# A change to a kernel

A Trainium2 kernel in Tile for eight cores. Each change is traced through the code before it is run; then its result is given, and at the end why.

## The inputs

From the reference program:

~~~python
D_MODEL = 2048
BATCH = 1
SEQ = 512
DEPTH = 1
PLE_DIM = 256
HEAD_DIM = 128
ATTN_HEADS = 8
RET_HEADS = 8
ATTN_WIDTH = ATTN_HEADS * HEAD_DIM
RET_WIDTH = RET_HEADS * HEAD_DIM
MIX_WIDTH = ATTN_WIDTH + RET_WIDTH
IN_COLS = 3 * ATTN_WIDTH + 4 * RET_WIDTH
D_FF = -(-(8 * D_MODEL) // (3 * 256)) * 256
MOBA_BLOCK = 256
MOBA_TOPK = 3
MOBA_Q_CHUNK = 32
RET_CHUNK = 128
ROPE_THETA = 10000.0
RMS_EPS = 1e-6
NEG_INF = -1e30
kernel_name = "hymba_moba_retnet_hybrid_layer"
_drawn_inputs = setup_float32
def setup_float32(seed: int = 0) -> dict:
    key = jax.random.key(0)
    ks = jax.random.split(key, 20)
    f32 = jnp.float32
    nrm = lambda k, shape, fan: jax.random.normal(k, shape, f32) * (fan ** -0.5)
    gain = lambda k, shape: 1.0 + 0.05 * jax.random.normal(k, shape, f32)
    return {
        "x": jax.random.normal(ks[0], (BATCH, SEQ, D_MODEL), f32),
        "p": jax.random.normal(ks[1], (DEPTH, BATCH, SEQ, PLE_DIM), f32),
        "g_mix": gain(ks[2], (DEPTH, D_MODEL)),
        "w_in": nrm(ks[3], (DEPTH, D_MODEL, IN_COLS), D_MODEL),
        "q_norm": gain(ks[4], (DEPTH, HEAD_DIM)),
        "k_norm": gain(ks[5], (DEPTH, HEAD_DIM)),
        "g_ret": gain(ks[6], (DEPTH, RET_WIDTH)),
        "w_o": nrm(ks[7], (DEPTH, MIX_WIDTH, D_MODEL), MIX_WIDTH),
        "g_ffn": gain(ks[8], (DEPTH, D_MODEL)),
        "w_gate": nrm(ks[9], (DEPTH, D_MODEL, D_FF), D_MODEL),
        "w_up": nrm(ks[10], (DEPTH, D_MODEL, D_FF), D_MODEL),
        "w_down": nrm(ks[11], (DEPTH, D_FF, D_MODEL), D_FF),
        "g_ple": gain(ks[12], (DEPTH, D_MODEL)),
        "w_ple_gate": nrm(ks[13], (DEPTH, D_MODEL, D_MODEL), D_MODEL),
        "b_ple_gate": 0.01 * jax.random.normal(ks[14], (DEPTH, D_MODEL), f32),
        "w_ple_proj": nrm(ks[15], (DEPTH, PLE_DIM, D_MODEL), PLE_DIM),
    }
def setup_float32(seed=0):
    import zlib
    import numpy as np
    out = dict(_drawn_inputs(seed))
    spreads = {}
    factors = {'q_norm': 8.0, 'k_norm': 8.0, 'g_ret': 2.746, 'g_ple': 23.881, 'b_ple_gate': 200.0}
    for name, (base, spread) in spreads.items():
        noise = np.random.default_rng([zlib.crc32(name.encode()), seed]).standard_normal(out[name].shape)
        drawn = base * np.exp(spread * noise) if base else spread * noise
        out[name] = __import__('jax').numpy.asarray(drawn.astype(out[name].dtype))
    for name, factor in factors.items():
        out[name] = (out[name] * factor).astype(out[name].dtype)
    return out
def setup_inputs():
    return {k: jnp.asarray(v).astype(jnp.bfloat16) for k, v in setup_float32(0).items()}
~~~

## The kernel

This version passes the check below.

~~~python
import numpy as np
from concourse import bass, mybir
GROUPS = [list(range(8))]
ALL = ("core_a", "core_b", "hbm")
BF = mybir.dt.bfloat16
F32 = mybir.dt.float32
ACT = mybir.ActivationFunctionType
ALU = mybir.AluOpType
AXX = mybir.AxisListType.X
P = 128
NT = 4
EPS = 1e-6
NEG = -1e30
def input_shard_spec():
    return {
        "x": (None, None, ALL),
        "g_mix": (None, ALL),
        "w_o": (None, None, ALL),
        "w_gate": (None, None, ALL),
        "w_up": (None, None, ALL),
        "w_down": (None, ALL, None),
        "w_ple_gate": (None, None, ALL),
        "w_ple_proj": (None, None, ALL),
        "g_ffn": (None, ALL),
        "g_ple": (None, ALL),
        "b_ple_gate": (None, ALL),
        "g_ret": (None, ALL),
    }
def _rope_tables():
    pos = np.arange(512, dtype=np.float32)
    fa = np.power(np.float32(10000.0), -np.arange(0, 128, 2, dtype=np.float32) / np.float32(128))
    fr = np.power(np.float32(10000.0), -np.linspace(0.0, 1.0, 64, dtype=np.float32))
    out = []
    for f in (fa, fr):
        ang = (pos[:, None] * f[None, :].astype(np.float32)).astype(np.float32)
        out += [np.cos(ang), np.sin(ang), -np.sin(ang)]
    tab = np.stack(out, axis=1).astype(np.float32)
    return np.ascontiguousarray(tab.reshape(NT, P, 6 * 64).transpose(1, 0, 2).reshape(P, -1))
def _decay_tables():
    h = np.arange(8, dtype=np.float32)
    lg = np.log(1.0 - np.power(2.0, -5.0 - h)).astype(np.float64)
    m = np.arange(P)[:, None]
    c = np.arange(P)[None, :]
    tab = np.zeros((8, P, NT, P), np.float64)
    for j in range(NT):
        rel = (c - m + P * (3 - j)).astype(np.float64)
        for i in range(8):
            tab[i, :, j, :] = np.where(rel >= 0, np.exp(lg[i] * np.maximum(rel, 0.0)), 0.0)
    return np.ascontiguousarray((tab * 128.0**-0.5).astype(np.float32).reshape(8 * P, NT * P))
def _consts():
    q = np.arange(P)
    mask = np.where(q[None, :] > q[:, None], np.float32(NEG), np.float32(0.0))
    return np.concatenate([np.eye(P, dtype=np.float32), mask], axis=1).astype(mybir.dt.np(BF))
def kernel(tc, ins, outs):
    nc = tc.nc
    v, s, pe, sp = nc.vector, nc.scalar, nc.tensor, nc.sync
    out = outs[0][0]
    x = ins["x"][0]
    rope_d = nc.inline_tensor(_rope_tables(), name="rope_tab")
    decay_d = nc.inline_tensor(_decay_tables(), name="decay_tab")
    const_d = nc.inline_tensor(_consts(), name="const_tab")
    from contextlib import ExitStack
    with ExitStack() as es:
        wp = es.enter_context(tc.sbuf_pool(name="weights", bufs=1))
        wsh = es.enter_context(tc.sbuf_pool(name="wshared", bufs=16))
        cp = es.enter_context(tc.sbuf_pool(name="consts", bufs=1))
        w1 = es.enter_context(tc.sbuf_pool(name="work1", bufs=1))
        wk = es.enter_context(tc.sbuf_pool(name="work", bufs=2))
        bg = es.enter_context(tc.sbuf_pool(name="big", bufs=10))
        ps = es.enter_context(tc.psum_pool(name="psum", bufs=8))
        def big(shape, dt=BF):
            return bg.tile(shape, dt, name="big", tag="big")
        def bank(dt=F32):
            return ps.tile([P, 512 if dt == F32 else 1024], dt, name="bank", tag="bank")
        order = [("x", 0), ("x", 2), ("mix", 0), ("x1", 0), ("mix", 1), ("x1", 1), ("rs", 0),
                 ("mix", 2), ("x2", 0), ("x1", 2), ("rs", 1), ("mix", 3), ("o", 0), ("x2", 1), ("x1", 3), ("rs", 2),
                 ("o", 1), ("x2", 2), ("aa", 0), ("aa", 1), ("x2", 3), ("o", 2), ("o", 3)]
        opened = []
        def open_next():
            kind, t = order[0]
            if kind == "rs":
                return
            dst = [big([P, 8, {"o": 256, "mix": 256, "aa": 128}.get(kind, 258)]) for _ in range(2 if kind == "x" else 1)]
            cm = tc.collective(replica_groups=GROUPS, shared_outs=[d_[:] for d_ in dst], sems=1)
            opened.append((cm, cm.__enter__(), dst))
        def gather(kind, t, *srcs):
            assert order.pop(0) == (kind, t)
            cm, cc, dst = opened.pop()
            (recv,) = cc.sems
            how = {"rearrange": "R p S f -> S p R f"} if kind == "aa" else {"repeat": "R p f -> S p R f"}
            inc = sum(cc.remote_dma_broadcast_einops(d_[:], src, remote_sem=recv, **how) for d_, src in zip(dst, srcs))
            cc.wait_inc(recv, inc, acquire=[d_[:] for d_ in dst])
            cm.__exit__(None, None, None)
            if order:
                open_next()
            return dst if len(dst) > 1 else dst[0]
        def reduce_scatter(t, dst, src):
            assert order.pop(0) == ("rs", t)
            with tc.collective(replica_groups=GROUPS, shared_outs=[dst], shared_ins=[src], sems=1) as cc:
                (recv,) = cc.sems
                inc = cc.remote_dma_broadcast_einops(dst, src, remote_sem=recv, reduce="R p S n -> S p n", op=ALU.add)
                cc.wait_inc(recv, inc, acquire=[dst], acquire_for_writing=[src])
            open_next()
        xown = cp.tile([P, NT, 256], BF, name="xown")
        sp.dma_start(out=xown[:], in_=x.rearrange("(t p) c -> p t c", p=P))
        cst = cp.tile([P, 2, P], BF, name="cst")
        s.dma_start(out=cst[:].rearrange("p a b -> p (a b)"), in_=const_d[:, :])
        gv = cp.tile([8, P], BF, name="gv")
        gvm = cp.tile([2, P], BF, name="gvm")
        s.dma_start(out=gvm[:], in_=ins["g_mix"][0].rearrange("(k p) -> k p", p=P))
        warm_in = cp.tile([P, 1], F32, name="warm_in")
        v.memset(warm_in[:], 0.0)
        s.activation(warm_in[:], warm_in[:], ACT.Square)
        qkg = cp.tile([P, 2, P], BF, name="qkg")
        bple = cp.tile([P, 256], BF, name="bple")
        win = [wsh.tile([P, 7, P], BF, name="wsh", tag="wsh") for k in range(16)]
        wv = ins["w_in"][0].rearrange("(k p) (s c) -> k p s c", p=P, s=7)
        pid = sp.partition_id()
        win_dma = []
        SYNC = mybir.DependencyInfo(mybir.DependencyClass.Sync, mybir.DependencyReason.DATA)
        for k in range(16):
            i = sp.dma_start(out=win[k][:], in_=wv[k, :, :, bass.ds(pid * P, P)])
            i = getattr(i, "ins", i)
            if k >= 3:
                tc.add_manual_dep(i, win_dma[k - 3].name, SYNC, reason="pace the bulk loads")
            win_dma.append(i)
            if k == 8:
                for r, n in enumerate(("g_ffn", "g_ple")):
                    sp.dma_start(out=gv[2 * r : 2 * r + 2, :], in_=ins[n][0].rearrange("(k p) -> k p", p=P))
                sp.dma_start(out=gv[4:5, :], in_=ins["g_ret"][:, :])
                sp.dma_start(out=qkg[:, 0, :], in_=ins["q_norm"][0].partition_broadcast(P))
                sp.dma_start(out=qkg[:, 1, :], in_=ins["k_norm"][0].partition_broadcast(P))
                sp.dma_start(out=bple[:], in_=ins["b_ple_gate"][0].partition_broadcast(P))
        rope = cp.tile([P, NT, 2, 3, 64], F32, name="rope")
        rope2 = rope[:].rearrange("p t a b f -> p (t a b f)")
        sp.dma_start(out=rope2[:, 0:384], in_=rope_d[:, 0:384])
        decay = cp.tile([P, NT, P], F32, name="decay")
        sp.dma_start(out=decay[:].rearrange("p a c -> p (a c)"), in_=decay_d[bass.ds(pid * P, P), :])
        sp.dma_start(out=rope2[:, 384:1536], in_=rope_d[:, 384:1536])
        paced = []
        def load(dst, src):
            i = sp.dma_start(out=dst, in_=src)
            i = getattr(i, "ins", i)
            if len(paced) >= 5:
                tc.add_manual_dep(i, paced[-5].name, SYNC,
                                  reason="pace the bulk loads")
            paced.append(i)
        wo = [wp.tile([P, 4, 256], BF, name=f"wo{i}") for i in range(4)]
        wov = ins["w_o"][0].rearrange("(k p) c -> p k c", p=P)
        for i in range(4):
            load(wo[i][:], wov[:, 4 * i : 4 * i + 4, :])
        wgu = [wp.tile([P, 2, 704], BF, name=f"wgu{k}") for k in range(16)]
        for a, n in enumerate(("w_gate", "w_up")):
            for k in range(16):
                load(wgu[k][:, a, :], ins[n][0][k * P : (k + 1) * P, :])
        wtl = [wp.tile([P, P], BF, name=f"wtl{k}") for k in range(16)]
        def build_tail():
            for k in range(16):
                nc.gpsimd.tensor_copy(wtl[k][:].rearrange("p (a b) -> p a b", a=2), wgu[k][:, :, 640:704])
        wd = {}
        wd5 = [wp.tile([P, 1024], BF, name=f"wd5_{g}") for g in range(2)]
        for g in range(2):
            nc.gpsimd.memset(wd5[g][64:128, :], 0.0)
        def load_late():
            for k in range(6):
                n = P if k < 5 else 64
                for g in range(2):
                    w = wd5[g] if k == 5 else wsh.tile([P, 1024], BF, name="wsh", tag="wsh")
                    wd[k, g] = w
                    load(w[0:n, :], ins["w_down"][0][k * P : k * P + n, g * 1024 : (g + 1) * 1024])
            for i in range(4):
                w = wsh.tile([P, 4, 256], BF, name="wsh", tag="wsh")
                wpg.append(w)
                load(w[:], wpv[:, 4 * i : 4 * i + 4, :])
            load(pin[:], ins["p"][0, 0].rearrange("(t p) c -> p t c", p=P))
            load(wpj[:], ins["w_ple_proj"][0].rearrange("(k p) c -> p k c", p=P))
        pin = cp.tile([P, NT, 256], BF, name="pin")
        wpj = wp.tile([P, 2, 256], BF, name="wpj")
        wpg = []
        wpv = ins["w_ple_gate"][0].rearrange("(k p) c -> p k c", p=P)
        idb = cst[:, 0, :]
        msk = cst[:, 1, :]
        mcol = cp.tile([P, 1], BF, name="mcol")
        v.memset(mcol[:], 1.0 / 2048.0)
        onb = cp.tile([P, P], BF, name="onb")
        v.memset(onb[:], 1.0)
        gT = cp.tile([P, 7], F32, name="gT")
        gmix, gffn, gple, gret = gT[:, 0:2], gT[:, 2:4], gT[:, 4:6], gT[:, 6:7]
        def gains(lo, n, src):
            gp = bank(BF)
            pe.transpose(gp[:, 0:n], src[0:n, :], idb[0:n, 0:n])
            v.tensor_copy(gT[:, lo : lo + n], gp[:, 0:n])
        gains(0, 2, gvm)
        idf = cp.tile([P, P], F32, name="idf")
        ms = cp.tile([P, NT], F32, name="ms")
        rx = cp.tile([P, NT], F32, name="rx")
        rxd = cp.tile([P, NT], F32, name="rxd")
        rxh = cp.tile([P, NT], F32, name="rxh")
        hT = {}
        I32 = mybir.dt.int32
        def rsqrt(o, i):
            n = i.shape[1]
            h = wk.tile([P, 4], F32, name="nwh")
            y = wk.tile([P, 4], F32, name="nwy")
            y2 = wk.tile([P, 4], F32, name="nwz")
            for c in range(n):
                cc = slice(c, c + 1)
                v.tensor_scalar(h[:, cc], i[:, cc], EPS, -0.5, ALU.add, ALU.mult)
            for c in range(n):
                cc = slice(c, c + 1)
                v.tensor_scalar(y[:, cc].bitcast(I32), h[:, cc].bitcast(I32), 1, -1, ALU.logical_shift_right, ALU.bitwise_xor)
            for c in range(n):
                cc = slice(c, c + 1)
                v.tensor_scalar(y[:, cc].bitcast(I32), y[:, cc].bitcast(I32), float(0x9EF759E0), None, ALU.add)
            for it in range(2):
                for c in range(n):
                    cc = slice(c, c + 1)
                    v.scalar_tensor_tensor(y2[:, cc], y[:, cc], h[:, cc], y[:, cc], ALU.mult, ALU.mult)
                for c in range(n):
                    cc = slice(c, c + 1)
                    v.scalar_tensor_tensor((o if it == 1 else y)[:, cc], y2[:, cc], 1.5, y[:, cc], ALU.add, ALU.mult)
        def stage_x(t0, after=None):
            pays = []
            for t in (t0, t0 + 1):
                pay = wk.tile([P, 258], BF, name="pay0")
                jk = wk.tile([P, 256], BF, name="jk0")
                tp = bank(BF)
                for b in range(2):
                    pe.transpose(tp[:, b * P : (b + 1) * P], xown[:, t, b * P : (b + 1) * P], idb)
                s.activation(jk[:], xown[:, t, :], ACT.Square, scale=2048.0**-0.5, accum_out=ms[:, t : t + 1])
                for b in range(2):
                    v.tensor_scalar(pay[:, b * P : (b + 1) * P], tp[:, b * P : (b + 1) * P], gmix[:, b : b + 1], None, ALU.mult)
                pays.append(pay)
            for t, pay in zip((t0, t0 + 1), pays):
                i = v.tensor_copy(pay[:, 256:257], ms[:, t : t + 1])
                if after is not None:
                    tc.add_manual_dep(getattr(i, "ins", i), after.name, SYNC, reason="this exchange behind the loads that come first")
                v.tensor_tensor(pay[:, 257:258], ms[:, t : t + 1], pay[:, 256:257], ALU.subtract)
            hT[t0], hT[t0 + 1] = gather("x", t0, *[pay[:] for pay in pays])
        def stat_x(t):
            m = wk.tile([P, 1], F32, name="mx")
            v.tensor_reduce(m[:], hT[t][:, :, 256:258], mybir.AxisListType.XY, ALU.add)
            rsqrt(rx[:, t : t + 1], m[:])
            v.tensor_scalar(rxd[:, t : t + 1], rx[:, t : t + 1], 128.0**-0.5, None, ALU.mult)
            v.tensor_scalar(rxh[:, t : t + 1], rx[:, t : t + 1], 0.5, None, ALU.mult)
        za, zb = {}, {}
        def stage_a(ts):
            for t in ts:
                za[t], zb[t] = bank(), bank()
            for k in range(16):
                st, sp_ = k == 0, k == 15
                for t in ts:
                    w = win[k]
                    hk = hT[t][:, k // 2, (k % 2) * P : (k % 2 + 1) * P]
                    pe.matmul(za[t][:, 0:512], hk, w[:, 0:4, :], start=st, stop=sp_)
                    pe.matmul(zb[t][:, 0:384], hk, w[:, 4:7, :], start=st, stop=sp_)
                yield
        qkT = [cp.tile([P, 4, P], BF, name=f"qkT{t}") for t in range(NT)]
        vv = [cp.tile([P, 2, P], BF, name=f"vv{t}") for t in range(NT)]
        mixall = {}
        def stage_b(t):
            A, B = za[t], zb[t]
            n = t + 1
            r1 = rx[:, t : t + 1]
            m2 = wk.tile([P, 2], F32, name="m2")
            jk = wk.tile([P, 2, P], BF, name="jk")
            for h in range(2):
                s.activation(jk[:, h, :], A[:, h * P : (h + 1) * P], ACT.Square,
                             scale=rxd[:, t : t + 1], accum_out=m2[:, h : h + 1])
            rs2 = wk.tile([P, 2], F32, name="rs2")
            zr_s = w1.tile([P, 2, P], F32, name="zr_s")
            s.activation(zr_s[:, 0, :], A[:, 384:512], ACT.Copy, scale=r1)
            s.activation(zr_s[:, 1, :], B[:, 0:128], ACT.Copy, scale=r1)
            s.activation(vv[t][:, 1, :], B[:, 128:256], ACT.Copy, scale=r1)
            zg = wk.tile([P, P], F32, name="zg")
            s.activation(zg[:], B[:, 256:384], ACT.Copy, scale=rxh[:, t : t + 1])
            sl = wk.tile([P, P], F32, name="sl")
            s.activation(sl[:], zg[:], ACT.Tanh)
            s.activation(vv[t][:, 0, :], A[:, 256:384], ACT.Copy, scale=r1)
            rsqrt(rs2[:], m2[:])
            sqk = wk.tile([P, 2], F32, name="sqk")
            v.tensor_scalar(sqk[:], rs2[:], r1, None, ALU.mult)
            qk = wk.tile([P, 4, P], BF, name="qk")
            def rope_mul(kind, z_, e):
                zz = z_[:].rearrange("p h (a f) -> p h a f", a=2)
                m_ = w1.tile([P, 2, 2, 64], F32, name=f"mb{kind}")
                e.tensor_tensor(m_[:, :, 0, :], zz[:, :, 1, :], rope[:, t, kind, 2, :].unsqueeze(1).to_broadcast([P, 2, 64]), ALU.mult)
                e.tensor_tensor(m_[:, :, 1, :], zz[:, :, 0, :], rope[:, t, kind, 1, :].unsqueeze(1).to_broadcast([P, 2, 64]), ALU.mult)
                cc = rope[:, t, kind, 0, :].unsqueeze(1).to_broadcast([P, 4, 64])
                z4 = z_[:].rearrange("p h (a f) -> p (h a) f", a=2)
                e.tensor_tensor(z4, z4, cc, ALU.mult)
                e.tensor_tensor(qk[:, 2 * kind : 2 * kind + 2, :].rearrange("p h f -> p (h f)"),
                                z_[:].rearrange("p h f -> p (h f)"), m_[:].rearrange("p h a f -> p (h a f)"), ALU.add)
            rope_mul(1, zr_s, nc.gpsimd)
            yield
            za_s = w1.tile([P, 2, P], F32, name="za_s")
            for h in range(2):
                v.scalar_tensor_tensor(za_s[:, h, :], A[:, h * P : (h + 1) * P], sqk[:, h : h + 1], qkg[:, h, :], ALU.mult, ALU.mult)
            rope_mul(0, za_s, v)
            yield
            tp = bank(BF)
            for h in range(4):
                pe.transpose(tp[:, h * P : (h + 1) * P], qk[:, h, :], idb)
            v.tensor_copy(qkT[t][:].rearrange("p a b -> p (a b)"), tp[:, 0:512])
            yield
            R = bank()
            for j in range(n):
                pe.matmul(R[:, j * P : (j + 1) * P], qkT[j][:, 3, :], qkT[t][:, 2, :], start=True, stop=True)
            S = bank()
            for j in range(n):
                pe.matmul(S[:, j * P : (j + 1) * P], qkT[t][:, 0, :], qkT[j][:, 1, :], start=True, stop=j < t)
            pe.matmul(S[:, t * P : n * P], idb, msk, start=False, stop=True)
            pr = wk.tile([P, 512], BF, name="pr")
            v.tensor_tensor(pr[:, 0 : n * P], R[:, 0 : n * P],
                            decay[:, NT - n :, :].rearrange("p a b -> p (a b)"), ALU.mult)
            nm = wk.tile([P, 2], F32, name="nm")
            v.tensor_reduce(nm[:, 0:1], S[:, 0 : n * P], AXX, ALU.max, negate=True)
            v.tensor_scalar(nm[:, 1:2], nm[:, 0:1], 128.0**-0.5, None, ALU.mult)
            pf = w1.tile([P, 512], F32, name="pf")
            l = wk.tile([P, 2], F32, name="l")
            s.activation(pf[:, 0 : n * P], S[:, 0 : n * P], ACT.Exp, bias=nm[:, 1:2],
                         scale=128.0**-0.5, accum_out=l[:, 0:1])
            yield
            rr = bank()
            for j in range(n):
                pe.matmul(rr[:, 0:P], pr[:, j * P : (j + 1) * P], vv[j][:, 1, :], start=j == 0, stop=j == t)
            mr = wk.tile([P, 2], F32, name="mr")
            s.activation(jk[:, 0, :], rr[:, 0:P], ACT.Square, scale=128.0**-0.5, accum_out=mr[:, 0:1])
            v.reciprocal(l[:, 1:2], l[:, 0:1])
            pb = wk.tile([P, 512], BF, name="pb")
            v.tensor_scalar(pb[:, 0 : n * P], pf[:, 0 : n * P], l[:, 1:2], None, ALU.mult)
            yield
            pt = bank(BF)
            for j in range(n):
                pe.transpose(pt[:, j * P : (j + 1) * P], pb[:, j * P : (j + 1) * P], idb)
            pts = wk.tile([P, 512], BF, name="pts")
            s.copy(pts[:, 0 : n * P], pt[:, 0 : n * P])
            v.scalar_tensor_tensor(sl[:], sl[:], 1.0, zg[:], ALU.add, ALU.mult)
            rsqrt(mr[:, 1:2], mr[:, 0:1])
            ro = wk.tile([P, P], BF, name="ro")
            v.scalar_tensor_tensor(ro[:], rr[:, 0:P], mr[:, 1:2], sl[:], ALU.mult, ALU.mult)
            yield
            aT = bank()
            for j in range(n):
                pe.matmul(aT[:, 0:P], vv[j][:, 0, :], pts[:, j * P : (j + 1) * P], start=j == 0, stop=j == t)
            rT = bank(BF)
            pe.transpose(rT[:, 0:P], ro[:], idb)
            mix = wk.tile([P, 2, P], BF, name="mix")
            v.tensor_copy(mix[:, 0, :], aT[:, 0:P])
            v.tensor_scalar(mix[:, 1, :], rT[:, 0:P], gret, None, ALU.mult)
            mixall[t] = gather("mix", t, mix[:].rearrange("p a b -> p (a b)"))
        def stat_rows(t, sq, pay):
            st = bank()
            for b in range(2):
                pe.matmul(st[:, 0:1], sq[:, b, :], mcol[:], start=b == 0, stop=b == 1)
            v.tensor_copy(pay[:, 256:257], st[:, 0:1])
            v.tensor_tensor(pay[:, 257:258], st[:, 0:1], pay[:, 256:257], ALU.subtract)
        def token_scale(recv, name):
            m = wk.tile([P, 2], F32, name=name + "m")
            mh = wk.tile([P, 1], F32, name=name + "h")
            ml = wk.tile([P, 1], F32, name=name + "l")
            mb16 = wk.tile([P, 1], BF, name=name + "b")
            v.tensor_reduce(m[:, 0:1], recv[:, :, 256:258], mybir.AxisListType.XY, ALU.add)
            rsqrt(m[:, 1:2], m[:, 0:1])
            v.tensor_copy(mb16[:], m[:, 1:2])
            v.tensor_copy(mh[:], mb16[:])
            v.tensor_tensor(ml[:], m[:, 1:2], mh[:], ALU.subtract)
            dg = wk.tile([P, 2, P], BF, name=name + "g")
            v.tensor_scalar(dg[:, 0, :], idb, mh[:], None, ALU.mult)
            v.tensor_scalar(dg[:, 1, :], idb, ml[:], None, ALU.mult)
            def spread():
                rb = bank()
                for i in range(2):
                    pe.matmul(rb[:, 0:P], onb[:], dg[:, i, :], start=i == 0, stop=i == 1)
                o = wk.tile([P, P], F32, name=name + "d")
                v.tensor_copy(o[:], rb[:, 0:P])
                return o
            return spread
        x1o, x1all, rb2s, x2o, x2all = {}, {}, {}, {}, {}
        def stage_c(t):
            pay = wk.tile([P, 258], BF, name="pay2")
            sq = wk.tile([P, 2, P], BF, name="sq")
            xo = cp.tile([P, 256], F32, name=f"x1o{t}")
            x1o[t] = xo
            xcs = []
            for b in range(2):
                xc = bank()
                xcs.append(xc)
                cs = slice(b * P, (b + 1) * P)
                pe.matmul(xc[:, 0:P], xown[:, t, cs], idb, start=True, stop=False)
                for h in range(2):
                    for R in range(8):
                        k = h * 8 + R
                        pe.matmul(xc[:, 0:P], wo[k // 4][:, k % 4, cs], mixall[t][:, R, h * P : (h + 1) * P],
                                  start=False, stop=k == 15)
                s.activation(sq[:, b, :], xc[:, 0:P], ACT.Square)
                v.tensor_scalar(pay[:, cs], xc[:, 0:P], gffn[:, b : b + 1], None, ALU.mult)
                yield
            for b in range(2):
                s.copy(xo[:, b * P : (b + 1) * P], xcs[b][:, 0:P])
            yield
            stat_rows(t, sq, pay)
            x1all[t] = gather("x1", t, pay[:])
        hTs = [cp.tile([P, 6, P], BF, name=f"ffh{i}") for i in range(2)]
        for i in range(2):
            nc.gpsimd.memset(hTs[i][64:128, 5, :], 0.0)
        def stage_f(t):
            xa = x1all[t]
            G, Z = bank(), bank()
            def blocks(dst, j, w):
                for k in range(16):
                    pe.matmul(dst[:, j * P : (j + 1) * P], w(k),
                              xa[:, k // 2, (k % 2) * P : (k % 2 + 1) * P], start=k == 0, stop=k == 15)
            for j in range(4):
                blocks(G, j, lambda k: wgu[k][:, 0, j * P : (j + 1) * P])
                if j == 1:
                    spread = token_scale(xa, "rs1")
                if j == 3:
                    rs = spread()
                yield
            blocks(Z, 0, lambda k: wgu[k][:, 0, 512:640])
            yield
            blocks(Z, 2, lambda k: wtl[k][:])
            rb2 = wk.tile([P, P], F32, name="rb2")
            v.scalar_tensor_tensor(rb2[:], rs[:], 0.5, rs[:], ALU.mult, ALU.mult)
            rb2s[t] = rb2
            h = hTs[t % 2]
            gs = w1.tile([P, 6, P], F32, name="gs")
            gf = gs[:].rearrange("p a b -> p (a b)")
            v.tensor_tensor(gs[:, 0:4, :], G[:].rearrange("p (a b) -> p a b", a=4), rs[:].unsqueeze(1).to_broadcast([P, 4, P]), ALU.mult)
            s.activation(gf[:, 0:512], gf[:, 0:512], ACT.Tanh, scale=0.5)
            v.scalar_tensor_tensor(gf[:, 0:512], gf[:, 0:512], 1.0, G[:], ALU.add, ALU.mult)
            if t == NT - 1:
                v.tensor_tensor(gs[:, 0:4, :], gs[:, 0:4, :], rb2[:].unsqueeze(1).to_broadcast([P, 4, P]), ALU.mult)
            yield
            blocks(Z, 1, lambda k: wgu[k][:, 1, 512:640])
            v.tensor_tensor(gs[:, 4, :], Z[:, 0:P], rs[:], ALU.mult)
            v.tensor_tensor(gs[0:64, 5, :], Z[0:64, 256:384], rs[0:64, :], ALU.mult)
            s.activation(gf[:, 512:640], gf[:, 512:640], ACT.Tanh, scale=0.5)
            s.activation(gf[0:64, 640:768], gf[0:64, 640:768], ACT.Tanh, scale=0.5)
            v.scalar_tensor_tensor(gf[:, 512:640], gf[:, 512:640], 1.0, Z[:, 0:P], ALU.add, ALU.mult)
            v.scalar_tensor_tensor(gf[0:64, 640:768], gf[0:64, 640:768], 1.0, Z[0:64, 256:384], ALU.add, ALU.mult)
            if t == NT - 1:
                v.tensor_tensor(gs[:, 4, :], gs[:, 4, :], rb2[:], ALU.mult)
                v.tensor_tensor(gs[0:64, 5, :], gs[0:64, 5, :], rb2[0:64, :], ALU.mult)
            v.tensor_tensor(h[:, 4, :], gf[:, 512:640], Z[:, P : 2 * P], ALU.mult)
            v.tensor_tensor(h[0:64, 5, :], gf[0:64, 640:768], Z[64:128, 256:384], ALU.mult)
            yield
            for j in range(4):
                U = bank()
                blocks(U, 0, lambda k: wgu[k][:, 1, j * P : (j + 1) * P])
                v.tensor_tensor(h[:, j, :], gf[:, j * P : (j + 1) * P], U[:, 0:P], ALU.mult)
                yield
            last = t == NT - 1
            pay = [big([P, 8, P]) for g in range(2)] if last else big([P, 2048])
            for g in range(4):
                dn = bank()
                for j in range(4):
                    c = 8 * (g % 2) + 2 * j + g // 2 if last else g * 4 + j
                    for i, k in enumerate((4, 5, 0, 1, 2, 3)):
                        pe.matmul(dn[:, j * P : (j + 1) * P], wd[k, c // 8][:, (c % 8) * P : (c % 8 + 1) * P], h[:, k, :],
                                  start=i == 0, stop=i == 5)
                if last:
                    dst = pay[g // 2][:, 4 * (g % 2) : 4 * (g % 2) + 4, :].rearrange("p a b -> p (a b)")
                    v.tensor_copy(dst[:, 0:256], dn[:, 0:256])
                    s.copy(dst[:, 256:512], dn[:, 256:512])
                    if g % 2:
                        rsd[t, g // 2] = gather("aa", g // 2, pay[g // 2][:])
                else:
                    if g % 2:
                        v.tensor_copy(pay[:, g * 512 : (g + 1) * 512], dn[:])
                    else:
                        s.copy(pay[:, g * 512 : (g + 1) * 512], dn[:])
                    if g == 3:
                        r = wk.tile([P, 256], BF, name="rsd")
                        reduce_scatter(t, r[:], pay[:].rearrange("p (s n) -> p s n", s=8))
                        rsd[t] = r
                yield
        rsd = {}
        def stage_d(t):
            x2 = x1o[t]
            tm = wk.tile([P, 256], F32, name="tm")
            v.tensor_tensor(tm[:].rearrange("p (a b) -> p a b", a=2), rsd[t][:].rearrange("p (a b) -> p a b", a=2),
                            rb2s[t][:].unsqueeze(1).to_broadcast([P, 2, P]), ALU.mult)
            v.tensor_tensor(x2[:], x2[:], tm[:], ALU.add)
            x2o[t] = x2
            pay = wk.tile([P, 258], BF, name="pay4")
            sq = wk.tile([P, 2, P], BF, name="sq4")
            s.activation(sq[:].rearrange("p a b -> p (a b)"), x2[:], ACT.Square)
            v.tensor_tensor(pay[:, 0:256].rearrange("p (a b) -> p a b", a=2), x2[:].rearrange("p (a b) -> p a b", a=2),
                            gple.unsqueeze(2).to_broadcast([P, 2, P]), ALU.mult)
            yield
            stat_rows(t, sq, pay)
            x2all[t] = gather("x2", t, pay[:])
        def stage_d_last():
            t = NT - 1
            x2 = x1o[t]
            x2o[t] = x2
            pay = wk.tile([P, 258], BF, name="pay4")
            sq = wk.tile([P, 2, P], BF, name="sq4")
            for b in range(2):
                cs = slice(b * P, (b + 1) * P)
                acc = bank()
                for R in range(8):
                    pe.matmul(acc[:, 0:P], idb, rsd[t, b][:, R, :], start=R == 0, stop=R == 7)
                v.tensor_tensor(x2[:, cs], x2[:, cs], acc[:, 0:P], ALU.add)
                s.activation(sq[:, b, :], x2[:, cs], ACT.Square)
                v.tensor_scalar(pay[:, cs], x2[:, cs], gple[:, b : b + 1], None, ALU.mult)
                if b == 0:
                    yield
            stat_rows(t, sq, pay)
            x2all[t] = gather("x2", t, pay[:])
        def warm(n):
            w = bank()
            for _ in range(n):
                pe.matmul(w[:], idb, wo[0][:, 0:2, :], start=True, stop=True)
        proj = cp.tile([P, NT, 256], F32, name="proj")
        def stage_p(t):
            tp = bank(BF)
            for b in range(2):
                pe.transpose(tp[:, b * P : (b + 1) * P], pin[:, t, b * P : (b + 1) * P], idb)
            pT = wk.tile([P, 2, P], BF, name="pT")
            v.tensor_copy(pT[:].rearrange("p a b -> p (a b)"), tp[:, 0:256])
            yield
            pj = bank()
            for k in range(2):
                pe.matmul(pj[:, 0:256], pT[:, k, :], wpj[:, k, :], start=k == 0, stop=k == 1)
            v.tensor_scalar(proj[:, t, :], pj[:, 0:256], 0.5, None, ALU.mult)
        def stage_e(t):
            xa = x2all[t]
            m = wk.tile([P, 2], F32, name="me")
            v.tensor_reduce(m[:, 0:1], xa[:, :, 256:258], mybir.AxisListType.XY, ALU.add)
            rsqrt(m[:, 1:2], m[:, 0:1])
            yield
            xt = bank()
            for b in range(2):
                pe.transpose(xt[:, b * P : (b + 1) * P], x2o[t][:, b * P : (b + 1) * P], idf[:])
            pg = bank()
            for k in range(16):
                pe.matmul(pg[:, 0:256], xa[:, k // 2, (k % 2) * P : (k % 2 + 1) * P], wpg[k // 4][:, k % 4, :],
                          start=k == 0, stop=k == 15)
            yield
            pre = wk.tile([P, 256], F32, name="pre")
            v.scalar_tensor_tensor(pre[:], pg[:, 0:256], m[:, 1:2], bple[:], ALU.mult, ALU.add)
            s.activation(pre[:], pre[:], ACT.Tanh, scale=0.5)
            v.scalar_tensor_tensor(pre[:], pre[:], 1.0, proj[:, t, :], ALU.add, ALU.mult)
            po = wk.tile([P, 256], BF, name="po")
            v.tensor_tensor(po[:], pre[:], xt[:, 0:256], ALU.add)
            oa = gather("o", t, po[:])
            sp.dma_start(out=out[t * P : (t + 1) * P, :], in_=oa[:].rearrange("p r f -> p (r f)"))
        def run(g, n=1):
            for _ in range(n):
                next(g, None)
        with tc.manual_schedule(engines={mybir.EngineType.PE, mybir.EngineType.DVE, mybir.EngineType.Activation, mybir.EngineType.Pool}):
            c = [stage_c(t) for t in range(NT)]
            d = [stage_d(t) for t in range(NT)]
            e = [stage_e(t) for t in range(NT)]
            f = [stage_f(t) for t in range(NT)]
            open_next()
            b = [stage_b(t) for t in range(NT)]
            d[NT - 1] = stage_d_last()
            stage_x(0)
            v.tensor_copy(idf[:], idb)
            stat_x(0)
            stat_x(1)
            a01 = stage_a((0, 1))
            run(a01, 17)
            stage_x(2, win_dma[13])
            gains(2, 5, gv)
            a2, a3 = stage_a((2,)), stage_a((3,))
            run(b[0], 2)
            run(a2, 8)
            run(b[0])
            run(a2, 1)
            run(b[0])
            run(a2, 2)
            run(b[0])
            run(a2, 3)
            run(b[0])
            run(a2, 3)
            run(b[0])
            stat_x(2)
            stat_x(3)
            run(b[1])
            run(a3, 6)
            run(c[0], 3)
            run(a3, 1)
            run(c[0])
            build_tail()
            run(b[1])
            run(a3, 10)
            load_late()
            p_ = [stage_p(t) for t in range(NT)]
            def weave(g, plan):
                for i in range(15):
                    run(g)
                    for x_ in plan.get(i, ()):
                        run(x_)
            B1, B2, B3 = b[1], b[2], b[3]
            C1, C2, C3 = c[1], c[2], c[3]
            D0, D1, D2, D3 = d
            E0, E1, E2, E3 = e
            weave(f[0], {0: [B1], 1: [B1], 2: [B1], 4: [B1], 6: [B1], 8: [B2], 10: [C1, C1, C1], 11: [C1, B2], 13: [B2]})
            weave(f[1], {0: [B2], 1: [B2], 3: [B2], 5: [B2], 6: [D0], 9: [D0, B3], 10: [C2, C2, C2], 11: [C2, B3], 13: [B3]})
            weave(f[2], {0: [B3], 1: [B3], 2: [p_[0]], 3: [B3], 4: [p_[0], E0], 5: [B3], 6: [E0, D1], 7: [E0], 9: [D1, p_[1]], 10: [C3, C3, C3],
                         11: [C3, p_[1], p_[2]], 12: [p_[2], p_[3]], 13: [E1, p_[3]]})
            weave(f[3], {0: [E1], 1: [E1], 6: [D2], 9: [D2], 12: [E2]})
            run(D3)
            run(E2)
            run(D3)
            run(E2)
            warm(8)
            run(E3, 3)
~~~

## The check

Each version is built for the chip and then run in the instruction-level simulator with its race detector on. The run must end, and the outputs must be finite and agree with the reference within bounds. A version can fail by a data race, a semaphore race, a deadlock, NaN or inf, wrong values, a read of memory that it has not written, or a refusal by the build. The simulator fills memory that was never written with NaN and refuses most reads of bytes that still belong to an earlier tile. Tile gives a tile its slot at its first write; tiles of one tag take their slots in the order in which the code first writes them, while other ready work may be reordered; a deadlock over slots is found when the kernel is built.

## Change 1, to the kernel above

~~~diff
--- before.py
+++ after.py
@@ -14,6 +14,7 @@
 def input_shard_spec():
     return {
         "x": (None, None, ALL),
+        "w_in": (None, None, ALL),
         "g_mix": (None, ALL),
         "w_o": (None, None, ALL),
         "w_gate": (None, None, ALL),
@@ -72,7 +73,7 @@
             return bg.tile(shape, dt, name="big", tag="big")
         def bank(dt=F32):
             return ps.tile([P, 512 if dt == F32 else 1024], dt, name="bank", tag="bank")
-        order = [("x", 0), ("x", 2), ("mix", 0), ("x1", 0), ("mix", 1), ("x1", 1), ("rs", 0),
+        order = [("x", 0), ("x", 2), ("z", 0), ("z", 1), ("mix", 0), ("z", 2), ("x1", 0), ("z", 3), ("mix", 1), ("x1", 1), ("rs", 0),
                  ("mix", 2), ("x2", 0), ("x1", 2), ("rs", 1), ("mix", 3), ("o", 0), ("x2", 1), ("x1", 3), ("rs", 2),
                  ("o", 1), ("x2", 2), ("aa", 0), ("aa", 1), ("x2", 3), ("o", 2), ("o", 3)]
         opened = []
@@ -80,14 +81,14 @@
             kind, t = order[0]
             if kind == "rs":
                 return
-            dst = [big([P, 8, {"o": 256, "mix": 256, "aa": 128}.get(kind, 258)]) for _ in range(2 if kind == "x" else 1)]
+            dst = [big([P, 8, {"o": 256, "mix": 256, "aa": 128, "z": 128}.get(kind, 258)], F32 if kind == "z" else BF) for _ in range(2 if kind == "x" else 1)]
             cm = tc.collective(replica_groups=GROUPS, shared_outs=[d_[:] for d_ in dst], sems=1)
             opened.append((cm, cm.__enter__(), dst))
         def gather(kind, t, *srcs):
             assert order.pop(0) == (kind, t)
             cm, cc, dst = opened.pop()
             (recv,) = cc.sems
-            how = {"rearrange": "R p S f -> S p R f"} if kind == "aa" else {"repeat": "R p f -> S p R f"}
+            how = {"rearrange": "R p S f -> S p R f"} if kind in ("aa", "z") else {"repeat": "R p f -> S p R f"}
             inc = sum(cc.remote_dma_broadcast_einops(d_[:], src, remote_sem=recv, **how) for d_, src in zip(dst, srcs))
             cc.wait_inc(recv, inc, acquire=[d_[:] for d_ in dst])
             cm.__exit__(None, None, None)
@@ -115,14 +116,13 @@
         bple = cp.tile([P, 256], BF, name="bple")
         win = [wsh.tile([P, 7, P], BF, name="wsh", tag="wsh") for k in range(16)]
         wv = ins["w_in"][0].rearrange("(k p) (s c) -> k p s c", p=P, s=7)
-        pid = sp.partition_id()
         win_dma = []
         SYNC = mybir.DependencyInfo(mybir.DependencyClass.Sync, mybir.DependencyReason.DATA)
         for k in range(16):
-            i = sp.dma_start(out=win[k][:], in_=wv[k, :, :, bass.ds(pid * P, P)])
+            i = sp.dma_start(out=win[k][:], in_=wv[k])
             i = getattr(i, "ins", i)
-            if k >= 3:
-                tc.add_manual_dep(i, win_dma[k - 3].name, SYNC, reason="pace the bulk loads")
+            if k >= 4:
+                tc.add_manual_dep(i, win_dma[k - 4].name, SYNC, reason="pace the bulk loads")
             win_dma.append(i)
             if k == 8:
                 for r, n in enumerate(("g_ffn", "g_ple")):
@@ -135,8 +135,14 @@
         rope2 = rope[:].rearrange("p t a b f -> p (t a b f)")
         sp.dma_start(out=rope2[:, 0:384], in_=rope_d[:, 0:384])
         decay = cp.tile([P, NT, P], F32, name="decay")
+        pid = sp.partition_id()
         sp.dma_start(out=decay[:].rearrange("p a c -> p (a c)"), in_=decay_d[bass.ds(pid * P, P), :])
         sp.dma_start(out=rope2[:, 384:1536], in_=rope_d[:, 384:1536])
+        apid, vpid = s.partition_id(), v.partition_id()
+        asend = {j: ((apid * 7 + j) & 7) * P for j in (0, 1, 2)}
+        vsend = {j: ((vpid * 7 + j) & 7) * P for j in (3, 4, 5, 6)}
+        arecv = {i: ((((apid + (i + 1)) >> 3) + i) & 7) * P for i in range(7)}
+        vrecv = {i: ((((vpid + (i + 1)) >> 3) + i) & 7) * P for i in range(2)}
         paced = []
         def load(dst, src):
             i = sp.dma_start(out=dst, in_=src)
@@ -194,8 +200,6 @@
         idf = cp.tile([P, P], F32, name="idf")
         ms = cp.tile([P, NT], F32, name="ms")
         rx = cp.tile([P, NT], F32, name="rx")
-        rxd = cp.tile([P, NT], F32, name="rxd")
-        rxh = cp.tile([P, NT], F32, name="rxh")
         hT = {}
         I32 = mybir.dt.int32
         def rsqrt(o, i):
@@ -222,7 +226,7 @@
         def stage_x(t0, after=None):
             pays = []
             for t in (t0, t0 + 1):
-                pay = wk.tile([P, 258], BF, name="pay0")
+                pay = w1.tile([P, 258], BF, name=f"pay0_{t}")
                 jk = wk.tile([P, 256], BF, name="jk0")
                 tp = bank(BF)
                 for b in range(2):
@@ -231,55 +235,60 @@
                 for b in range(2):
                     v.tensor_scalar(pay[:, b * P : (b + 1) * P], tp[:, b * P : (b + 1) * P], gmix[:, b : b + 1], None, ALU.mult)
                 pays.append(pay)
+            yield
+            e = nc.gpsimd if after is not None else v
             for t, pay in zip((t0, t0 + 1), pays):
-                i = v.tensor_copy(pay[:, 256:257], ms[:, t : t + 1])
+                i = e.tensor_copy(pay[:, 256:257], ms[:, t : t + 1])
                 if after is not None:
                     tc.add_manual_dep(getattr(i, "ins", i), after.name, SYNC, reason="this exchange behind the loads that come first")
-                v.tensor_tensor(pay[:, 257:258], ms[:, t : t + 1], pay[:, 256:257], ALU.subtract)
+                e.tensor_tensor(pay[:, 257:258], ms[:, t : t + 1], pay[:, 256:257], ALU.subtract)
             hT[t0], hT[t0 + 1] = gather("x", t0, *[pay[:] for pay in pays])
         def stat_x(t):
             m = wk.tile([P, 1], F32, name="mx")
             v.tensor_reduce(m[:], hT[t][:, :, 256:258], mybir.AxisListType.XY, ALU.add)
             rsqrt(rx[:, t : t + 1], m[:])
-            v.tensor_scalar(rxd[:, t : t + 1], rx[:, t : t + 1], 128.0**-0.5, None, ALU.mult)
-            v.tensor_scalar(rxh[:, t : t + 1], rx[:, t : t + 1], 0.5, None, ALU.mult)
-        za, zb = {}, {}
-        def stage_a(ts):
-            for t in ts:
-                za[t], zb[t] = bank(), bank()
+        zall = {}
+        def stage_a(t):
+            za, zb = bank(), bank()
             for k in range(16):
                 st, sp_ = k == 0, k == 15
-                for t in ts:
-                    w = win[k]
-                    hk = hT[t][:, k // 2, (k % 2) * P : (k % 2 + 1) * P]
-                    pe.matmul(za[t][:, 0:512], hk, w[:, 0:4, :], start=st, stop=sp_)
-                    pe.matmul(zb[t][:, 0:384], hk, w[:, 4:7, :], start=st, stop=sp_)
-                yield
+                hk = hT[t][:, k // 2, (k % 2) * P : (k % 2 + 1) * P]
+                pe.matmul(za[:, 0:512], hk, win[k][:, 0:4, :], start=st, stop=sp_)
+                pe.matmul(zb[:, 0:384], hk, win[k][:, 4:7, :], start=st, stop=sp_)
+                if k < 15:
+                    yield
+            pay = big([P, 8, P], F32)
+            pf = pay[:].rearrange("p a b -> p (a b)")
+            for j in (4, 5, 6, 3):
+                src = za[:, j * P : (j + 1) * P] if j < 4 else zb[:, (j - 4) * P : (j - 3) * P]
+                v.tensor_scalar(pf[:, bass.ds(vsend[j], P)], src, rx[:, t : t + 1], None, ALU.mult)
+            for j in (0, 1, 2):
+                s.activation(pf[:, bass.ds(asend[j], P)], za[:, j * P : (j + 1) * P], ACT.Copy, scale=rx[:, t : t + 1])
+            yield
+            zall[t] = gather("z", t, pay[:])
         qkT = [cp.tile([P, 4, P], BF, name=f"qkT{t}") for t in range(NT)]
         vv = [cp.tile([P, 2, P], BF, name=f"vv{t}") for t in range(NT)]
         mixall = {}
         def stage_b(t):
-            A, B = za[t], zb[t]
+            z = zall[t][:].rearrange("p a b -> p (a b)")
             n = t + 1
-            r1 = rx[:, t : t + 1]
+            def sec(i, where=arecv):
+                return z[:, bass.ds(where[i], P)]
             m2 = wk.tile([P, 2], F32, name="m2")
             jk = wk.tile([P, 2, P], BF, name="jk")
             for h in range(2):
-                s.activation(jk[:, h, :], A[:, h * P : (h + 1) * P], ACT.Square,
-                             scale=rxd[:, t : t + 1], accum_out=m2[:, h : h + 1])
-            rs2 = wk.tile([P, 2], F32, name="rs2")
+                s.activation(jk[:, h, :], sec(h), ACT.Square, scale=128.0**-0.5, accum_out=m2[:, h : h + 1])
+            sqk = wk.tile([P, 2], F32, name="sqk")
             zr_s = w1.tile([P, 2, P], F32, name="zr_s")
-            s.activation(zr_s[:, 0, :], A[:, 384:512], ACT.Copy, scale=r1)
-            s.activation(zr_s[:, 1, :], B[:, 0:128], ACT.Copy, scale=r1)
-            s.activation(vv[t][:, 1, :], B[:, 128:256], ACT.Copy, scale=r1)
+            s.copy(zr_s[:, 0, :], sec(3))
+            s.copy(zr_s[:, 1, :], sec(4))
+            s.copy(vv[t][:, 1, :], sec(5))
+            s.copy(vv[t][:, 0, :], sec(2))
             zg = wk.tile([P, P], F32, name="zg")
-            s.activation(zg[:], B[:, 256:384], ACT.Copy, scale=rxh[:, t : t + 1])
+            s.activation(zg[:], sec(6), ACT.Copy, scale=0.5)
             sl = wk.tile([P, P], F32, name="sl")
             s.activation(sl[:], zg[:], ACT.Tanh)
-            s.activation(vv[t][:, 0, :], A[:, 256:384], ACT.Copy, scale=r1)
-            rsqrt(rs2[:], m2[:])
-            sqk = wk.tile([P, 2], F32, name="sqk")
-            v.tensor_scalar(sqk[:], rs2[:], r1, None, ALU.mult)
+            rsqrt(sqk, m2[:])
             qk = wk.tile([P, 4, P], BF, name="qk")
             def rope_mul(kind, z_, e):
                 zz = z_[:].rearrange("p h (a f) -> p h a f", a=2)
@@ -295,7 +304,7 @@
             yield
             za_s = w1.tile([P, 2, P], F32, name="za_s")
             for h in range(2):
-                v.scalar_tensor_tensor(za_s[:, h, :], A[:, h * P : (h + 1) * P], sqk[:, h : h + 1], qkg[:, h, :], ALU.mult, ALU.mult)
+                v.scalar_tensor_tensor(za_s[:, h, :], sec(h, vrecv), sqk[:, h : h + 1], qkg[:, h, :], ALU.mult, ALU.mult)
             rope_mul(0, za_s, v)
             yield
             tp = bank(BF)
@@ -559,36 +568,51 @@
             open_next()
             b = [stage_b(t) for t in range(NT)]
             d[NT - 1] = stage_d_last()
-            stage_x(0)
+            x01, x23 = stage_x(0), stage_x(2, win_dma[11])
+            run(x01, 2)
+            run(x23)
             v.tensor_copy(idf[:], idb)
+            run(x23)
             stat_x(0)
+            a = [stage_a(t) for t in range(NT)]
+            run(a[0], 11)
             stat_x(1)
-            a01 = stage_a((0, 1))
-            run(a01, 17)
-            stage_x(2, win_dma[13])
+            for _ in range(5):
+                run(a[0])
+                run(a[1])
             gains(2, 5, gv)
-            a2, a3 = stage_a((2,)), stage_a((3,))
-            run(b[0], 2)
-            run(a2, 8)
+            run(a[0])
+            run(a[1], 6)
             run(b[0])
-            run(a2, 1)
+            run(a[1], 4)
+            stat_x(2)
+            run(a[1])
+            run(a[1])
+            run(a[2], 1)
             run(b[0])
-            run(a2, 2)
+            run(a[2], 4)
             run(b[0])
-            run(a2, 3)
+            run(a[2], 3)
             run(b[0])
-            run(a2, 3)
+            run(b[1])
+            run(a[2], 3)
             run(b[0])
-            stat_x(2)
             stat_x(3)
+            run(a[2], 3)
+            run(b[0])
+            run(a[2], 2)
+            run(b[0])
+            run(a[2], 2)
+            run(a[3], 4)
             run(b[1])
-            run(a3, 6)
             run(c[0], 3)
-            run(a3, 1)
+            run(a[3], 3)
             run(c[0])
+            run(b[1])
+            run(a[3], 9)
+            run(a[3], 2)
             build_tail()
             run(b[1])
-            run(a3, 10)
             load_late()
             p_ = [stage_p(t) for t in range(NT)]
             def weave(g, plan):
~~~

### Trace

1. The diff, hunk by hunk.
- Spec: `w_in` is now split over eight cores on its last axis.
- `order` gains z0..z3. `open_next` gives "z" one F32 `big` tile [P,8,128]. `gather` uses the "R p S f -> S p R f" exchange for it.
- `win` loads become `wv[k]`, paced by `k - 4`.
- `pid` moves below. New register offsets appear: `asend`, `vsend`, `arecv`, `vrecv`.
- `rxd` and `rxh` go.
- `stage_x` becomes a generator with `pay0_{t}` in `w1`; the late copies move to GpSimd.
- `stage_a` takes one t, scales z by `rx`, fills a `big` tile `pay` and gathers it.
- `stage_b` reads `zall[t]` instead of PSUM.
- The schedule at the end is rewritten.

2. Weight shapes. 7168 columns over 8 cores give 896 = 7*128. The view `(s c)` with s=7 gives c=128, so `wv[k]` is [128,7,128], the shape of `win[k]`. Core r holds global column blocks 7r to 7r+6. Pacing makes load k wait on load k-4, for k from 4 to 15; each edge points backward. No cycle arises there.

3. Is the routing right? Global block g = 7r+j belongs to head g mod 8, section g div 8. The send slot is (7r+j)&7, the head's core. Core 0 sends j=0..6 to slots 0..6. Core 3 holds 21..27 and uses slots 5,6,7,0,1,2,3. Core 7 holds 49..55 and uses slots 1..7. On receipt, section i of core d is block 8i+d, owned by (8i+d) div 7 = i + (1 if i+d >= 7). The code's `(((pid + (i+1)) >> 3) + i) & 7` gives the same: d=0, i=6 gives 6; d=7, i=0 gives 1; d=7, i=6 gives 7. The routing of the seven sections closes correctly.

4. Arithmetic of the new scaling. z already carries `rx`, so Square with scale 128**-0.5 accumulates the mean square, and `rsqrt(sqk, m2[:])` yields the q and k factors. The old code multiplied `rs2` by `r1` because A was raw. `zg` uses 0.5 on scaled z, matching the old `rxh`. `rsqrt` indexes `o[:, cc]`, which a tile accepts. Values agree.

5. Engine legality. The GpSimd copies touch `pay` and `ms`, both SBUF. The Trainium skill's PSUM page bars GpSimd from PSUM, and no PSUM operand is given to it. PSUM `za` and `zb` are read by VectorE and ScalarE, and both write SBUF. Dynamic offsets lie along the free axis, at multiples of 512 bytes in a 4096-byte row. In bounds.

6. Do the generators meet `order`? `x01` runs twice: staging, then gather x0. `x23` does likewise. `a[0]` gets 11+5=16 runs; the 16th does k=15 and the pay, and the later single run gathers z0. `a[1]` gets 5+6+4+1+1=17, ending with z1. `b[0]` gets its seventh run after `a[2]` has had 1+4+3+3+3+2=16, so mix0 precedes z2. `a[2]`'s next two runs gather z2 and then do nothing. `c[0]`'s fourth run gathers x1 0. `a[3]` gets 4+3+9=16, then 2 more: z3. `b[1]` has four runs before the weave, and trip 2 gathers mix1. The assertions hold.

7. `big` slots, ten of them. First uses: x0 (1,2), x2 (3,4), z0 receive (5), pay0 (6), z1 receive (7), pay1 (8), mix0 (9), pay2 (10), z2 receive (11), x1 0 (12), z3 receive (13), pay3 (14). By the eleventh, `hT[0]` and `hT[1]` have no readers left in code order, and pay0 is sent. Before pay3, `hT[3]` has its last matmul. Enough tiles retire, so no slot cycle appears. pay3 must however lie on bytes that an earlier `big` tile used.

8. PSUM banks. `a[0]` and `a[1]` hold four banks, and gains takes one. `b[0]` with `a[2]` holds two plus its short-lived banks. `c[0]` holds two beside `a[3]`'s two and `b[1]`'s. The pool's eight suffice. `zr_s` has one buffer: `b[1]`'s first stage comes after `b[0]` has consumed its copy.

9. Who writes all of `pay` before it is sent? The writers are `for j in (4, 5, 6, 3)` on VectorE and `for j in (0, 1, 2)` on ScalarE. That is seven writes of 128 columns: 896 of the 1024 columns. The tile is [P,8,128]. The missing slot on core r is (7r+7)&7 = 7-r: core 0 leaves slot 7, core 3 slot 4, core 7 slot 0. No memset of `pay` is printed.

10. Is the missing slot read? `zall[t] = gather("z", t, pay[:])` passes the whole tile, and `S` covers all eight destinations. So 512 bytes per partition that this tile never wrote are read by the remote DMA. The received garbage goes to slot 7-d on core d. The receive indices are i for i < 7-d and i+1 otherwise, so that slot is skipped. NaN therefore does not reach an output. But the source read itself still happens.

11. What do those bytes hold? For z0, slot 6 of the pool is fresh, so they can be never-written memory, filled with NaN. For pay3, the fourteenth of ten slots, they lie where a previous `big` tile was. Every earlier `big` tile spans the first 4096 bytes of its slot: 8*258*2=4128, 8*256*2=4096, or 4096 for z, of which a z payload leaves one block unwritten. So the hole can lie on another tile's data. The stated check refuses such a read. Each write's runtime address covers only its own 128 columns, unless the dynamic-offset writes claim the whole tile, which the printed lines do not show.

12. Ordering of the new accesses. ScalarE and VectorE write disjoint slots of `pay`, and the gather reads them after both through tile dependencies. The GpSimd copy and subtract work on the same partitions, and Tile orders the subtract behind the copy. No unordered pair is found.

13. Weighing. Routing, scaling, order and slots hold. The one fault is the eighth slot of `pay`, sent by every core in all four z exchanges without being written: fresh bytes first, possibly another tile's bytes by the fourth. It does not depend on the schedule. The likely failure is the refused or unwritten read; the remaining chance of passing is that the simulator only copies the unused bytes.

Verdict before the run: it reads memory that it has not written, or goes out of bounds (chance of passing: 36 in 100).

### Result

The version read memory that it had not written, or went out of bounds.

~~~text
concourse.bass_interp.WorkerFailure: Worker process crashed during simulation: 1 (exit code 1), 2 (exit code 1), 3 (exit code 1), 4 (exit code 1), 5 (exit code 1), 6 (exit code 1), 7 (exit code 1)
Worker 1 raised RuntimeError: Attempt to read data for sbuf tensor big_407 (id: 109) accessed memory that's uninitialized
(The other workers' errors are in this exception's `raised`, and on stderr.)
~~~

## Trying a fix

Steps 9 and 10 found this fault: the message's uninitialized read of sbuf tensor big_407 (id: 109) on worker 1 is likely the send of `pay`, whose slot `7-r` is unwritten. A repair must give all eight slots defined bytes before `gather("z", ...)`.

~~~diff
--- before.py
+++ after.py
@@ -259,4 +259,5 @@
                     yield
             pay = big([P, 8, P], F32)
+            v.memset(pay[:], 0.0)
             pf = pay[:].rearrange("p a b -> p (a b)")
             for j in (4, 5, 6, 3):
~~~

The memset writes all 1024 columns of each z payload, so the unused slot carries zeros, which no receive index selects. Tile orders the seven section writes behind it, including those of ScalarE. VectorE still makes the first write in the same code position, so the order of slots is unchanged. The remaining risk is a second fault behind the first: a register offset, a race over the dynamic slices or a wrong value. Passing is more likely than not. Chance of passing: 77 in 100.

The patched version passed the check.

The pass confirms that the unwritten block of `pay` was what the check refused. The patch keeps the change. It alters no value that any core uses: the added zeros that remain lie in the block that every receiver skips, so the patch only satisfies the check. It writes more than the hole needs: 896 of the 1024 zeroed columns are overwritten, and ScalarE's three sections wait for VectorE's memset. By the code, clearing only the block at `((vpid * 7 + 7) & 7) * P` would fill the same hole.

## Why change 1 failed

The deciding rule is that every byte a push like this one reads must have been written, used later or not. It comes from the stated check and the message. Before the change nothing was sent from such a tile: each core computed its own heads' z in PSUM, and `stage_b` read only written columns there. By the code a chip would get right values, since the push only copies and the receive offsets skip the block; no run on a chip is shown.

The trace in hindsight. Steps 9 and 10 decided it, and they hold. Recounted, the slot 7-r, the owner index of sections 0 to 6, the runs up to each z gather and the order of the fourteen `big` tiles also agree with the code.

Step 11 left open whether dynamic-offset writes "claim the whole tile". The failing run and the pass of the patched version show that they did not make the missing block count as written. They also settle step 13's doubt whether the simulator "only copies the unused bytes". That the failing `pay` was the one of z0, on a fresh slot, is likely; the message names no exchange. Step 11's view of the fourth `pay` stays untested, since the failing run stopped on uninitialized bytes and the patched version writes the whole tile. The message does not list worker 8, core 7, although the code leaves slot 0 unwritten there too; why is not shown.

To carry over. When a change sends a whole padded tile through an eight-way exchange, count the blocks written against the blocks the push reads. A block that no receiver uses must still be written on the sender for this checker.
